# A change to a kernel

A Trainium2 kernel in Tile. Each change is traced through the code before it is run; then its result is given, and at the end why.

## The inputs

From the reference program:

~~~python
D_MODEL = 1024
BATCH = 1
SEQ = 512
DEPTH = 1
GM_WIDTH = D_MODEL // 2
GM_GROUPS = 8
GM_CHUNK = 128
DIL_PAIRS = ((128, 1), (512, 4), (2048, 16))
N_DIL = len(DIL_PAIRS)
HEADS_PER_GROUP = 8
HEAD_DIM = 64
ATT_WIDTH = HEADS_PER_GROUP * HEAD_DIM
N_ATT_HEADS = N_DIL * HEADS_PER_GROUP
ATT_BLOCK = 128
NEG_INF = -1e30
REL_BUCKETS = 32
REL_MAX_EXACT = 16
REL_MAX_DIST = 2048
N_EXPERTS = 32
TOP_K = 4
D_EXPERT = D_MODEL
SWIGLU_LIMIT = 7.0
SWIGLU_ALPHA = 1.702
MOE_BLOCK = 128
DN_ALPHA = (2 * DEPTH) ** 0.25
DN_BETA = (8 * DEPTH) ** -0.25
LN_EPS = 1e-5
UV_COLS = 2 * GM_WIDTH
QKV_COLS = N_DIL * 3 * ATT_WIDTH
GATE_COLS = 2 * D_MODEL
IN_COLS = UV_COLS + QKV_COLS + GATE_COLS
_first_inputs = first_inputs
_narrow_inputs = first_inputs
GRID_W = 64
CTX_LEN = 256
M_HEADS = 4
M_DH = 128
M_W = M_HEADS * M_DH
M_CHUNK = 128
CONV_W = 3
N_GATES = 4 * M_HEADS
A_HEADS = 8
A_KV = 2
A_REP = A_HEADS // A_KV
A_DH = 64
A_W = A_HEADS * A_DH
A_KVW = A_KV * A_DH
Q_BLOCK = 128
def setup_inputs(seed=0):
    out = dict(first_inputs(seed))
    for name, value in second_inputs(seed + 1).items():
        if name != "x":
            out[name + "_2"] = value
    return out
def setup_inputs(seed=0):
    import zlib
    import numpy as np
    out = dict(_drawn_inputs(seed))
    spreads = {}
    factors = {'conv_b_2': 64.0, 'mh_norm_w_2': 3.776}
    for name, (base, spread) in spreads.items():
        noise = np.random.default_rng([zlib.crc32(name.encode()), seed]).standard_normal(out[name].shape)
        drawn = base * np.exp(spread * noise) if base else spread * noise
        out[name] = __import__('jax').numpy.asarray(drawn.astype(out[name].dtype))
    for name, factor in factors.items():
        out[name] = (out[name] * factor).astype(out[name].dtype)
    return out
~~~

## The kernel

This version passes the check below. Parts that the changes do not touch are left out, as marked.

~~~python
import numpy as np
from contextlib import ExitStack
import concourse.bass as bass
import concourse.tile as tile
from concourse import mybir
F32 = mybir.dt.float32
F32R = mybir.dt.float32r
BF = mybir.dt.bfloat16
I32 = mybir.dt.int32
U32 = mybir.dt.uint32
AF = mybir.ActivationFunctionType
OP = mybir.AluOpType
AX = mybir.AxisListType
PSUM = bass.MemoryType.PSUM
DRAM = bass.MemoryType.DRAM
T = 512
D = 1024
NB = 4
# ... lines 19 to 25 left out
def rsqrt(E, v, n, iters=4, np_=128):
# ... lines 27 to 40 left out
def ln_stats(E, srcs, eps=1e-5, np_=128):
# ... lines 42 to 45 left out
        st = p.tile([128, len(pieces), 6], F32, tag=f"ln_st{len(pieces)}", name="ln_st", bufs=3)[0:np_]
# ... lines 47 to 51 left out
    return mv, rsqrt(E, v, n, np_=np_)
def split(E, hi, lo, src, lo_eng=None, hi_eng=None):
    (hi_eng or E.nc.scalar.copy)(hi, src)
    (lo_eng or E.nc.vector).tensor_tensor(lo, src, hi, OP.subtract)
def row_bcast(E, pool, col, name, add=0.0):
# ... lines 57 to 62 left out
        ps = E.ps.tile([128, 512], F32, tag="ps", name="ps")
# ... lines 64 to 72 left out
        raw = E.wraw.tile([128, 2, D], F32, tag="wraw", name="graw")
        raw2 = E.wraw.tile([128, 2, D], F32, tag="wraw", name="graw2")
# ... lines 75 to 81 left out
def load_split(E, src, lo_eng=None):
    nc = E.nc
    raw = E.wraw.tile([128, 2048], F32, tag="wraw", name="wraw")
    nc.sync.dma_start(raw, src)
    hi = E.whi.tile([128, 2048], F32R, tag="whi", name="whi")
    lo = E.whi.tile([128, 2048], F32R, tag="wlo", name="wlo")
    split(E, hi, lo, raw, lo_eng)
    return hi, lo
def mm3(E, ps, a, b, start, stop):
    mm = E.nc.tensor.matmul
    mm(ps, a[0], b[0], start=start, stop=False)
    mm(ps, a[0], b[1], start=False, stop=False)
    mm(ps, a[1], b[0], start=False, stop=stop)
def gemm_A(E, pieces, xh, xl, evac, kt=8):
    w = 2048 // kt
    for c, src in enumerate(pieces):
        hi, lo = load_split(E, src)
        hi = hi.rearrange("p (k n) -> p k n", k=kt)
        lo = lo.rearrange("p (k n) -> p k n", k=kt)
        for t in range(w // 128):
            ps = E.ps.tile([128, 512], F32, tag="ps", name="psA")
# ... lines 103 to 106 left out
def gemm_B(E, pieces, lhs, evac, kt=8, nb=NB):
    per = kt // 4
    for c in range(len(pieces) // per):
        pss = [E.ps.tile([128, 512], F32, tag="ps", name="psB") for _ in range(nb)]
        for q in range(per):
            hi, lo = load_split(E, pieces[c * per + q])
            hi = hi.rearrange("p (k n) -> p k n", k=4)
            lo = lo.rearrange("p (k n) -> p k n", k=4)
# ... lines 115 to 120 left out
def block1(E, a, x1_out):
    nc, tc = E.nc, E.tc
    with ExitStack() as ctx:
        ent = ctx.enter_context
        E.wraw = ent(tc.tile_pool(name="wraw", bufs=3))
        E.whi = ent(tc.tile_pool(name="whi", bufs=2))
        E.work = ent(tc.tile_pool(name="work1", bufs=2))
        ps = E.ps = ent(tc.tile_pool(name="ps1", bufs=8, space=PSUM))
        keep = ent(tc.tile_pool(name="keep1", bufs=1))
        dr = ent(tc.tile_pool(name="dr1", bufs=1, space=DRAM))
# ... lines 131 to 148 left out
            p = ps.tile([128, T], F32, tag="ps", name="pt")
            for b in range(NB):
                nc.tensor.transpose(p[:, b * 128:(b + 1) * 128], x[:, b, j * 128:(j + 1) * 128], E.ident)
            f = work.tile([128, T], F32, tag="hf", name="hf")
# ... lines 153 to 167 left out
        for hf in range(2):
            src = a["gm_b_s"]
# ... lines 170 to 173 left out
        gemm_B(E, [win[i] for i in range(0, 2)], lambda k, b: (hh[:, k, b * 128:b * 128 + 128], hl[:, k, b * 128:b * 128 + 128]), ev_v)
# ... lines 175 to 177 left out
        gemm_A(E, [win[i] for i in range(2, 4)], hh, hl, ev_u)
# ... lines 179 to 187 left out
        gemm_A(E, [win[i] for i in range(4, 8)], hh, hl, ev_ga)
# ... lines 189 to 191 left out
            p = ps.tile([128, NB, 128], F32, tag="ps", name="psg")
# ... lines 193 to 197 left out
            s = work.tile([128, NB, 128], F32, tag="hf", name="sg")
# ... lines 199 to 216 left out
        for g in range(3):
            kw = 256 if g == 0 else 128
            W = kw + 128
# ... lines 220 to 222 left out
            p = ps.tile([128, 512], F32, tag="ps", name="psb")
            nc.tensor.matmul(p[0:8, 0:256], rb[:, g * 8:g * 8 + 8], oh[:, g, :], start=True, stop=True)
            nd, top, st = ((129, 255, 1), (128, 127, 1), (32, 127, 4))[g]
# ... lines 226 to 228 left out
            src = bass.AP(scr.tensor, scr.offset + 127, [[W - 1, 128], [128 * W, 8], [1, kw]])
# ... lines 230 to 235 left out
        for g in range(3):
            base = 8 + 6 * g
# ... lines 238 to 246 left out
            def lhs(k, b):
# ... lines 248 to 253 left out
            for hp in range(4):
                po = ps.tile([128, 512], F32, tag="ps", name="po")
                for i in range(2):
                    h = 2 * hp + i
                    r = slice(64 * i, 64 * i + 64)
                    for u0, nu, nk in batches:
                        kw = nk * 128
                        S = ps.tile([128, nu, kw], F32, tag="ps", name="S")
                        for ui in range(nu):
                            u = u0 + ui
                            k0 = u * 128 + 128 - kw
# ... lines 265 to 268 left out
                        L = work.tile([128, nu, kw], F32, tag="L", name="L")
# ... lines 270 to 276 left out
                        pt = ps.tile([128, nu, nk, 128], F32, tag="ps", name="pt")
# ... lines 278 to 280 left out
                        PT = work.tile([128, nu, nk, 128], F32, tag="PT", name="PT")
# ... lines 282 to 290 left out
        late = tc.alloc_tile_pool(name="late1", bufs=1)
# ... lines 292 to 295 left out
                p = ps.tile([8, T], F32, tag="ps", name="pst")
# ... lines 297 to 315 left out
        bl = late.tile([128, 4, T], F32R, name="bl")
        for hp in range(4):
            for g in range(3):
                p = ps.tile([128, T], F32, tag="ps", name="pw")
# ... lines 320 to 323 left out
            split(E, bh[:, hp, :], bl[:, hp, :], OT[0][:, hp, :])
        gts = {}
        def ev_gb(t, p):
            gts[t] = late.tile([128, T], F32, tag="gt", name="gt", bufs=4)
            nc.scalar.activation(gts[t], p, AF.Sigmoid)
        def ev_b(t, p):
            gt = gts.pop(t)
            nc.vector.tensor_tensor(gt, gt, p, OP.mult)
            nc.gpsimd.tensor_tensor(mg[:, t, :], mg[:, t, :], gt, OP.add)
        for i in range(4):
            gemm_A(E, [win[26 + i]], hh, hl, lambda t, p: ev_gb(2 * i + t, p))
            if i % 2:
                gemm_A(E, [a["wbb"][i // 2]], bh, bl, lambda t, p: ev_b(4 * (i // 2) + t, p), kt=4)
        gemv(E, a["wada"], scb, mod, 16, 32, bada)
        late.release()
        apool.release()
        hpool.release()
        fin = ent(tc.tile_pool(name="fin1", bufs=1))
        mh = fin.tile([128, 8, T], F32R, name="mh")
        ml = fin.tile([128, 8, T], F32R, name="ml")
        for j in range(8):
            split(E, mh[:, j, :], ml[:, j, :], mg[:, j, :])
        E.work = fin
# ... lines 347 to 353 left out
        def ev_o(c, b, p):
            s = slice(c * 512, c * 512 + 512)
            t = work.tile([128, 512], F32, tag="hf", name="t")
            nc.vector.tensor_tensor(t, p, g1b[:, s], OP.mult)
            nc.vector.scalar_tensor_tensor(xr[:, b, s], xr[:, b, s], ALPHA, t, op0=OP.mult, op1=OP.add)
# ... lines 359 to 379 stand in the diff
        sh2b = row_bcast(E, pre, mod[:, 24:32], "sh2b")
        z = pre.tile([128, D], F32, name="z")
        nc.gpsimd.memset(z, 0.0)
        for b in range(NB):
            nc.scalar.dma_start(yd[b * 128:(b + 1) * 128, :], z)
        h2 = pre.tile([128, NB, D], F32, name="h2")
        h2T = pre.tile([128, 8, T], F32, name="h2T")
        wr = pre.tile([128, 8, 32], F32, name="wr")
        nc.scalar.dma_start(wr, a["wrouter"])
# ... lines 389 to 394 stand in the diff
            for hf in range(2):
                nc.scalar.dma_start(braw[32 * hf:32 * hf + 32, :], a["bexp"][:, m, :])
            nc.scalar.copy(btmp, braw)
            nc.vector.tensor_copy(ball[0:32, m, :], btmp[0:32, :])
# ... lines 399 to 404 stand in the diff
                for j in range(4):
                    nc.tensor.transpose(p[:, j, :], h2[:, b, (j4 * 4 + j) * 128:(j4 * 4 + j + 1) * 128], E.ident)
                nc.scalar.copy(h2T[:, j4 * 4:j4 * 4 + 4, b * 128:b * 128 + 128], p)
        A = pre.tile([128, NB, 64], F32, name="A")
        W = pre.tile([128, NB, 32], F32, name="W")
        for b in range(NB):
            p = ps.tile([128, 32], F32, tag="ps", name="pl")
# ... lines 412 to 423 left out
            nc.vector.tensor_scalar(e4, m8[:, 0:4], m8[:, 0:1], None, op0=OP.subtract)
            nc.scalar.activation(e4, e4, AF.Exp)
            nc.vector.tensor_reduce(s1[:, 0:1], e4, axis=AX.X, op=OP.add)
# ... lines 427 to 429 left out
            nc.vector.tensor_tensor(oh, E.iota[:, None, 0:32].to_broadcast([128, 4, 32]),
                                    f8[:, 0:4, None].to_broadcast([128, 4, 32]), OP.is_equal)
            nc.vector.tensor_reduce(A[:, b, 0:32], oh.rearrange("p j e -> p e j"), axis=AX.X, op=OP.add)
            nc.vector.tensor_copy(A[:, b, 32:64], A[:, b, 0:32])
            nc.vector.tensor_tensor(oh, oh, e4[:, :, None].to_broadcast([128, 4, 32]), OP.mult)
            nc.vector.tensor_reduce(W[:, b, :], oh.rearrange("p j e -> p e j"), axis=AX.X, op=OP.add)
# ... lines 436 to 442 stand in the diff
        p = ps.tile([128, 512], F32, tag="ps", name="pc2")
        for b in range(NB):
            nc.tensor.matmul(p[0:64, 0:1], A[:, b, :], E.ones[:, 0:1], start=(b == 0), stop=(b == NB - 1))
        nc.vector.tensor_copy(cs[:, 0:1], p[0:64, 0:1])
        nc.vector.scalar_tensor_tensor(cs[:, 1:2], cs[:, 0:1], 32.0, E.pidx32[0:64, :], op0=OP.mult, op1=OP.subtract)
# ... lines 448 to 454 stand in the diff
        p = ps.tile([128, 512], F32, tag="ps", name="po")
        nc.tensor.matmul(p[0:1, 0:32], E.pidx32[0:32, :], perm[0:32, :], start=True, stop=True)
        order = rt.tile([1, 32], I32, name="order")
        nc.vector.tensor_copy(order, p[0:1, 0:32])
        AT = pre.tile([32, 2, T], F32, name="AT")
        for i, src in enumerate((A, W)):
            p = ps.tile([32, T], F32, tag="ps", name="pat")
            for b in range(NB):
                nc.tensor.transpose(p[:, b * 128:b * 128 + 128], src[:, b, 0:32], E.ident)
            nc.vector.tensor_copy(AT[:, i, :], p)
        Ar = pre.tile([128, NB, 32], F32, name="Ar")
        Wr = rt.tile([128, NB, 32], F32, name="Wr")
        for i, dst in enumerate((Ar, Wr)):
            p = ps.tile([128, NB, 32], F32, tag="ps", name="par")
            for b in range(NB):
                nc.tensor.matmul(p[:, b, :], AT[:, i, b * 128:b * 128 + 128], perm[0:32, :], start=True, stop=True)
            nc.vector.tensor_copy(dst, p)
        posm = rt.tile([128, NB, 32], F32, name="posm")
        p = ps.tile([128, NB, 32], F32, tag="ps", name="pp")
        for b in range(NB):
            for c in range(b + 1):
                nc.tensor.matmul(p[:, b, :], E.triu1 if c == b else E.ones, Ar[:, c, :], start=(c == 0), stop=(c == b))
# ... lines 477 to 560 stand in the diff
            nc.sync.dma_start(pos, ovt[bass.DynSlice(it, 1)].rearrange("o p c -> p (o c)"))
            bc = wk.tile([64, 1], F32, tag="obc", name="obc", bufs=1)
            nc.sync.dma_start(bc, ovb[bass.DynSlice(it, 1)].rearrange("o p -> p o"))
            bcr = wk.tile([64, 1], F32R, tag="obcr", name="obcr", bufs=1)
            nc.vector.tensor_copy(bcr, bc)
# ... lines 566 to 574 stand in the diff
        lng = fin.tile([128, D], F32, name="lng2")
        lnb = fin.tile([128, D], F32, name="lnb2")
        nc.scalar.dma_start(lng, bcast_row(a["ln2_g"], D))
        nc.scalar.dma_start(lnb, bcast_row(a["ln2_b"], D))
# ... lines 579 to 610 stand in the diff
            k = 4 * hf + j
# ... lines 612 to 666 stand in the diff
    nc.scalar.dma_start(s2, bcast_row(a["c_2"], D))
    nc.scalar.activation(s2, s2, AF.Silu)
    sx = pool.tile([128, D], F32, name="sx2")
    nc.scalar.dma_start(sx, bcast_row(a["c_ctx_2"], D))
    nc.scalar.activation(sx, sx, AF.Silu)
    bm = pool.tile([128, 48], F32, name="bm2")
    nc.scalar.dma_start(bm, a["bmod2"])
    for c in range(12):
        raws = [E.wraw.tile([128, 2, D], F32, tag="wraw", name="graw") for _ in range(2)]
        for h in range(2):
            nc.sync.dma_start(raws[h], a["wmod2"][c, :, 2 * h:2 * h + 2, :])
        for i in range(4):
            for vec, dst in ((s2, E.mod2), (sx, E.modc)):
                if dst is E.modc and c >= 4:
# ... lines 681 to 689 left out
def transposed(E, src, nb, hh, hl, mul, add):
    nc = E.nc
    n = nb * 128
    for j in range(8):
        p = E.ps.tile([128, 512], F32, tag="ps", name="ptx")
        for b in range(nb):
            nc.tensor.transpose(p[:, b * 128:(b + 1) * 128], src[:, b, j * 128:(j + 1) * 128], E.ident)
        f = E.work.tile([128, 512], F32, tag="hf", name="hf")
        nc.vector.tensor_scalar(f[:, 0:n], p[:, 0:n], mul[:, j:j + 1], add[:, j:j + 1], op0=OP.mult, op1=OP.add)
        split(E, hh[:, j, :], hl[:, j, :], f[:, 0:n], lo_eng=nc.gpsimd)
def load_split_n(E, src, n):
    nc = E.nc
    raw = E.wraw.tile([128, 2048], F32, tag="wraw", name="wraw")
    nc.sync.dma_start(raw[:, 0:n], src)
    hi = E.whi.tile([128, 2048], F32R, tag="whi", name="whi")
    lo = E.whi.tile([128, 2048], F32R, tag="wlo", name="wlo")
    split(E, hi[:, 0:n], lo[:, 0:n], raw[:, 0:n])
    return hi, lo
def block2(E, a, x1):
    nc, tc = E.nc, E.tc
    with ExitStack() as ctx:
        ent = ctx.enter_context
        ps = E.ps = ent(tc.tile_pool(name="ps3", bufs=8, space=PSUM))
# ... lines 713 to 729 left out
        work = E.work = tc.alloc_tile_pool(name="work3", bufs=2)
        E.wraw = tc.alloc_tile_pool(name="wraw3", bufs=3)
# ... lines 732 to 734 left out
        E.whi = tc.alloc_tile_pool(name="whi3", bufs=2)
# ... lines 736 to 744 left out
        def conv(t, p, n, dst, scale=None):
# ... lines 746 to 752 left out
        def proj_A(pieces, sets):
            for c, src in enumerate(pieces):
                hi, lo = load_split(E, src)
                hi = hi.rearrange("p (k n) -> p k n", k=8)
                lo = lo.rearrange("p (k n) -> p k n", k=8)
                for t in range(2):
                    for xh, xl, n, ev in sets:
                        p = ps.tile([128, 512], F32, tag="ps", name="psA")
# ... lines 761 to 764 left out
        def proj_B(pieces, n, nb, evac):
            pss = [ps.tile([128, 512], F32, tag="ps", name="psB") for _ in range(nb)]
            for q in range(2):
                hi, lo = load_split_n(E, pieces[q], 4 * n)
                hi = hi[:, 0:4 * n].rearrange("p (k n) -> p k n", k=4)
                lo = lo[:, 0:4 * n].rearrange("p (k n) -> p k n", k=4)
# ... lines 771 to 798 left out
        E.work = tc.alloc_tile_pool(name="watt3", bufs=2)
# ... lines 800 to 804 left out
        E.wraw = tc.alloc_tile_pool(name="wraw3b", bufs=2)
        E.whi = tc.alloc_tile_pool(name="whi3b", bufs=2)
# ... lines 807 to 809 left out
            p = ps.tile([128, 512], F32, tag="ps", name="pm")
# ... lines 811 to 814 left out
        E.work = fin
# ... lines 816 to 831 left out
def mlstm(E, a, pool, qT, kT, v1, so, gt, hs):
    nc, ps, work = E.nc, E.ps, E.work
    L = 768
    GI = pool.tile([4, 2, L], F32, name="GI")
    GF = pool.tile([4, 2, L], F32, name="GF")
# ... lines 837 to 839 left out
            p = ps.tile([4, 512], F32, tag="ps", name="pg")
# ... lines 841 to 843 left out
    X = pool.tile([4, 2, L], F32, name="X")
    nc.vector.scalar_tensor_tensor(X, GF, -1.0, GF, op0=OP.mult, op1=OP.max)
    nc.scalar.activation(X, X, AF.Exp, scale=-1.0)
    nc.scalar.activation(X, X, AF.Ln, bias=1.0)
    nc.vector.scalar_tensor_tensor(GF, GF, 0.0, X, op0=OP.min, op1=OP.subtract)
# ... lines 849 to 855 left out
    al = pool.tile([4, 2, 6], F32, name="al")
# ... lines 857 to 859 left out
    for i in range(6):
        for d in range(2):
            c = steps[d][i] * 128
            lo, hi = c, c + 128
# ... lines 864 to 873 left out
    nc.scalar.activation(Bc, Bc, AF.Exp, scale=-1.0)
    WI = pool.tile([4, 2, 512], F32, name="WI")
    Wr = GF
# ... lines 877 to 890 left out
    p = ps.tile([128, 48], F32, tag="ps", name="pdc")
# ... lines 892 to 895 left out
    for qi, src in enumerate((GI, WI, Bc, Wr)):
        p = ps.tile([128, 2, 6, 4], F32, tag="ps", name="pcl")
# ... lines 898 to 910 left out
        p = ps.tile([128, 4, 128], F32, tag="ps", name="pkn")
# ... lines 912 to 916 left out
        p = ps.tile([128, 4, 128], F32, tag="ps", name="pS")
# ... lines 918 to 926 left out
                p = ps.tile([128, 4, 128], F32, tag="ps", name="pA")
# ... lines 928 to 936 left out
                    p1 = ps.tile([128, 2, 129], F32, tag="ps", name="p1")
                    p2 = ps.tile([128, 2, 129], F32, tag="ps", name="p2")
# ... lines 939 to 960 left out
                    p = ps.tile([128, 2, 129], F32, tag="ps", name="pU")
# ... lines 962 to 994 left out
    t = work.tile([128, 8, 2, 16], F32, tag="rt", name="rt")
# ... lines 996 to 1002 left out
    t2 = work.tile([128, 8, 2, 16], F32, tag="rt", name="rt2")
# ... lines 1004 to 1007 left out
    nc, ps, work = E.nc, E.ps, E.work
# ... lines 1009 to 1016 left out
    pk = [ps.tile([128, 512], F32, tag="ps", name="pk") for _ in range(2)]
# ... lines 1018 to 1029 left out
        p = ps.tile([128, 4, 128], F32, tag="ps", name="pq")
# ... lines 1031 to 1034 left out
        po = ps.tile([128, 512], F32, tag="ps", name="po")
# ... lines 1036 to 1038 left out
                s1 = ps.tile([128, 512], F32, tag="ps", name="s1")
                s2 = ps.tile([128, 512], F32, tag="ps", name="s2")
# ... lines 1041 to 1055 left out
                    pt = ps.tile([128, 4, 128], F32, tag="ps", name="pt")
# ... lines 1057 to 1091 left out
    pf = tk.tile([128, nh, 16], BF, tag="pf", name="pf")
# ... lines 1093 to 1117 left out
    nc.vector.tensor_reduce(gs, g, axis=AX.X, op=OP.add)
    nc.vector.reciprocal(gs, gs)
    nc.vector.tensor_tensor(g, g, gs[:, :, None].to_broadcast([128, nh, 16]), OP.mult)
def peer(E, a, x1, out):
    nc, tc = E.nc, E.tc
    mod = E.mod2
    with ExitStack() as ctx:
        ent = ctx.enter_context
        dr = ent(tc.tile_pool(name="dr4", bufs=1, space=DRAM))
        keep = ent(tc.tile_pool(name="keep4", bufs=1))
        ps = E.ps = tc.alloc_tile_pool(name="ps4", bufs=8, space=PSUM)
# ... lines 1129 to 1132 left out
        E.offs, E.iota16 = offb[:, 0:2], offb[:, 2:3]
# ... lines 1134 to 1140 left out
        xd = dr.tile([T, D], F32, name="xd")
        tk = ent(tc.tile_pool(name="tk4", bufs=1))
        e12 = tk.tile([128, NB, 2, 8, 16], F32, name="e12")
        gw = tk.tile([128, NB, 8, 16], F32, name="gw")
        pre = tc.alloc_tile_pool(name="pre4", bufs=1, side="right")
        E.work = pre
        E.wraw = tc.alloc_tile_pool(name="wraw4", bufs=2, side="right")
        E.whi = tc.alloc_tile_pool(name="whi4", bufs=2, side="right")
# ... lines 1149 to 1151 left out
        ix = pre.tile([128, NB, 16, 16], U32, name="ix")
        order = (2, 3, 1, 0)
# ... lines 1154 to 1156 left out
            p = ps.tile([128, 512], F32, tag="ps", name="ptx")
# ... lines 1158 to 1169 left out
                p = ps.tile([128, 512], F32, tag="ps", name="psA")
# ... lines 1171 to 1175 left out
                p = ps.tile([128, NB, 128], F32, tag="ps", name="psc")
# ... lines 1177 to 1264 left out
            p = ps.tile([128, 4, 128], F32, tag="ps", name="pT")
# ... lines 1266 to 1272 left out
                    p = ps.tile([128, 4, 128], F32, tag="ps", name="pG")
# ... lines 1274 to 1288 left out
        ps = E.ps = ent(tc.tile_pool(name="ps5", bufs=2, space=PSUM))
        psy = ent(tc.tile_pool(name="psy4", bufs=1, space=PSUM))
        dn = tc.alloc_tile_pool(name="dn4", bufs=2, side="right")
        E.wraw = tc.alloc_tile_pool(name="wraw5", bufs=3, side="right")
        E.whi = tc.alloc_tile_pool(name="whi5", bufs=3, side="right")
        Gv = G.rearrange("t a c -> t (a c)")
        y = [[psy.tile([128, 512], F32, name=f"y{b}{n}") for n in range(2)] for b in range(3)]
        NC = 32
# ... lines 1297 to 1300 left out
        def v_part(c, cT, n, b):
            if b == 0:
                vw[n] = load_split5(E, a["pv"][c, n], 2 + n)
            hi, lo = vw[n]
            for i in range(4):
                st, sp = c == 0 and i == 0, c == NC - 1 and i == 3
# ... lines 1307 to 1311 left out
        def s_part(c, w, b):
            pS = ps.tile([128, 512], F32, tag="ps", name="pS")
            for k in range(8):
                hi, lo = w[k // 4][0][:, k % 4, :], w[k // 4][1][:, k % 4, :]
# ... lines 1316 to 1333 left out
            p = ps.tile([128, 4, m], F32, tag="ps", name="pc")
# ... lines 1335 to 1378 left out
def load_split5(E, src, i):
    nc = E.nc
    raw = E.wraw.tile([128, 2048], F32, tag="wraw", name="wraw")
    nc.sync.dma_start(raw, src)
    hi = E.whi.tile([128, 2048], F32R, tag="whi", name="whi")
    lo = E.whi.tile([128, 2048], F32R, tag="wlo", name="wlo")
    split(E, hi, lo, raw, lo_eng=nc.vector if i == 0 else nc.gpsimd)
    return hi.rearrange("p (k n) -> p k n", k=4), lo.rearrange("p (k n) -> p k n", k=4)
def ln_apply(E, out, src, g, b, np_=128):
# ... lines 1388 to 1397 left out
def constants():
# ... lines 1399 to 1406 left out
    s4 = np.zeros((4, 4, 128), np.float32)
# ... lines 1408 to 1419 left out
    pos = np.stack([t // 64, t % 64], 2).astype(np.float32)
# ... lines 1421 to 1450 left out
def prep(inp):
# ... lines 1452 to 1479 left out
    for hf in range(2):
        for q in range(2):
            for c, w in ((4 * hf + q, wg), (4 * hf + 2 + q, wu), (8 + 2 * hf + q, wd)):
                we[:, c] = w[:, q, :, :, hf, :].transpose(0, 2, 1, 3)
    o["wexp"] = we.reshape(32, 12, 128, 2048)
# ... lines 1485 to 1504 left out
    o["pu"] = np.stack(piece_B(f["peer_u_2"][0].T, 0, 16384)).reshape(32, 2, 128, 2048)
# ... lines 1506 to 1512 left out
def setup(E, ctx, a):
    nc, tc = E.nc, E.tc
    ent = ctx.enter_context
    E.const = ent(tc.tile_pool(name="const", bufs=1))
    E.small = ent(tc.tile_pool(name="small", bufs=2))
    E.ident = E.const.tile([128, 128], F32, name="ident")
    nc.scalar.dma_start(E.ident, a["c_ident"])
    E.ones = E.const.tile([128, 128], F32, name="ones")
    nc.gpsimd.memset(E.ones, 1.0)
    E.magic = E.const.tile([128, 1], I32, name="magic")
    nc.gpsimd.memset(E.magic, 0x5f3759e0)
    for n, sh in (("triu1", [128, 128]), ("iota", [128, 512]), ("pidx32", [128, 1]), ("caps", [32, 1]),
                  ("tokid", [128, NB, 2])):
        load_const(E, a, E.const, n, sh)
# ... lines 1527 to 1542 stand in the diff
    arrs = prep(inputs)
    nc = _bacc.Bacc("TRN2", target_bir_lowering=False, num_devices=1)
    aps = {}
# ... lines 1546 to 1555 left out
~~~

## The check

Each version is built for the chip and then run in the instruction-level simulator with its race detector on. The run must end, and the outputs must be finite and agree with the reference within bounds. A version can fail by a data race, a semaphore race, a deadlock, NaN or inf, wrong values, a read of memory that it has not written, or a refusal by the build. The simulator fills memory that was never written with NaN and refuses most reads of bytes that still belong to an earlier tile. Tile gives a tile its slot at its first write; tiles of one tag take their slots in the order in which the code first writes them, while other ready work may be reordered; a deadlock over slots is found when the kernel is built. The race detector takes semaphore waits and drains, with what follows from them, as order. Queue order serves between TensorE's matmuls and transposes, except in the row-tile case below; on another engine it does not order a compute instruction's write after an earlier compute instruction's read, whatever the distance. It also counts as data races, when nothing orders them, two engines on one PSUM bank and 32-partition quadrant, reads included; two matmuls from different row tiles of one tiling mode into one bank and quadrant; and two Pool instructions in which different Q7 cores both read or both write the same 16 partitions, the cores being counted from each operand's start partition. A wait on an engine's compute instruction covers its earlier compute instructions. Most reads of SBUF or PSUM bytes last written under another tensor's name are refused, padding included.

## Change 1, to the kernel above

~~~diff
--- before.py
+++ after.py
@@ -359,21 +359,22 @@
         gemm_B(E, [a["wout"][i] for i in range(4)], lambda k, b: (mh[:, k, b * 128:b * 128 + 128], ml[:, k, b * 128:b * 128 + 128]), ev_o)
         for b in range(NB):
             ln_apply(E, x1_out[:, b, :], xr[:, b, :], lng, lnb)
-CAPS = [384, 256, 256] + [128] * 29
+CAPS = [384, 192, 192] + [128] * 9 + [64] * 20
 NOV = 64
 def moe(E, a, x1):
     nc, tc = E.nc, E.tc
     mod = E.mod
     with ExitStack() as ctx:
         ent = ctx.enter_context
-        ps = E.ps = ent(tc.tile_pool(name="ps2", bufs=6, space=PSUM))
+        ps = E.ps = ent(tc.tile_pool(name="ps2", bufs=4, space=PSUM))
         pt = ent(tc.tile_pool(name="pt2", bufs=2, space=PSUM))
         dr = ent(tc.tile_pool(name="dr2", bufs=1, space=DRAM))
         rt = ent(tc.tile_pool(name="rt2", bufs=1))
         E.wraw = ent(tc.tile_pool(name="wraw2", bufs=4))
-        E.whi = ent(tc.tile_pool(name="whi2", bufs=3))
+        E.whi = ent(tc.tile_pool(name="whi2", bufs=4))
         h2d = dr.tile([T, D], F32, name="h2d")
         yd = dr.tile([T, D], F32, name="yd")
+        xd = dr.tile([T, D], F32, name="xd2")
         pre = tc.alloc_tile_pool(name="pre2", bufs=1)
         E.work = pre
         sc2b = row_bcast(E, pre, mod[:, 32:40], "sc2b", add=1.0)
@@ -389,6 +390,8 @@
         br = pre.tile([128, 32], F32, name="br")
         nc.scalar.dma_start(br, bcast_row(a["b_router"], 32))
         ball = rt.tile([64, 3, D], F32R, name="ball")
+        fold = rt.tile([128, 64], F32, name="fold")
+        nc.vector.tensor_tensor(fold, E.ident[:, 0:64], E.ident[:, 64:128], OP.add)
         for m in range(3):
             braw = pre.tile([64, D], F32, tag="braw", name="braw", bufs=2)
             btmp = pre.tile([64, D], F32R, tag="btmp", name="btmp", bufs=2)
@@ -399,6 +402,7 @@
             nc.vector.tensor_tensor(ball[32:64, m, :], braw[32:64, :], btmp[32:64, :], OP.subtract)
         for b in range(NB):
             ln_apply(E, h2[:, b, :], x1[:, b, :], sc2b, sh2b)
+            nc.scalar.dma_start(xd[b * 128:(b + 1) * 128, :], x1[:, b, :])
             nc.scalar.dma_start(h2d[b * 128:(b + 1) * 128, :], h2[:, b, :])
             for j4 in range(2):
                 p = ps.tile([128, 4, 128], F32, tag="ps", name="p")
@@ -436,7 +440,7 @@
         p = ps.tile([128, 512], F32, tag="ps", name="pc")
         for b in range(NB):
             nc.tensor.matmul(p[0:64, 0:32], E.ones[:, 0:64], A[:, b, 0:32], start=(b == 0), stop=(b == NB - 1))
-        cs = pre.tile([64, 8], F32, name="cs")
+        cs = rt.tile([64, 8], F32, name="cs")
         key = pre.tile([64, 32], F32, name="key")
         nc.vector.tensor_scalar(key, p[0:64, 0:32], 32.0, None, op0=OP.mult)
         nc.vector.tensor_tensor(key, key, E.iota[0:64, 0:32], OP.subtract)
@@ -448,7 +452,7 @@
         gt = pre.tile([64, 32], F32, name="gt")
         nc.vector.tensor_scalar(gt, key, cs[:, 1:2], None, op0=OP.is_gt)
         nc.vector.tensor_reduce(cs[:, 2:3], gt, axis=AX.X, op=OP.add)
-        perm = pre.tile([64, 32], F32, name="perm")
+        perm = rt.tile([64, 32], F32, name="perm")
         nc.vector.tensor_scalar(perm, E.iota[0:64, 0:32], cs[:, 2:3], None, op0=OP.is_equal)
         permr = rt.tile([64, 32], F32R, name="permr")
         nc.vector.tensor_copy(permr, perm)
@@ -477,84 +481,95 @@
         nc.vector.scalar_tensor_tensor(posm.rearrange("p a b -> p (a b)"), p.rearrange("p a b -> p (a b)"), 1.0,
                                        Ar.rearrange("p a b -> p (a b)"), op0=OP.add, op1=OP.mult)
         nc.vector.tensor_scalar(posm, posm, -1.0, None, op0=OP.add)
-        p = ps.tile([128, 512], F32, tag="ps", name="pn")
-        nc.tensor.matmul(p[0:32, 0:1], perm[0:32, :], cs[0:32, 0:1], start=True, stop=True)
-        oc = pre.tile([32, 8], F32, name="oc")
-        nc.vector.tensor_tensor(oc[:, 0:1], p[0:32, 0:1], E.caps, OP.subtract)
-        o4 = pre.tile([32, 4], F32, name="o4")
-        nc.vector.tensor_tensor(o4, oc[:, 0:1].to_broadcast([32, 4]), E.iota[0:32, 0:512:128], OP.is_gt)
-        nc.vector.tensor_reduce(oc[:, 1:2], o4, axis=AX.X, op=OP.add)
-        p = ps.tile([128, 512], F32, tag="ps", name="pn2")
-        nc.tensor.matmul(p[0:32, 0:1], E.triu1[0:32, 0:32], oc[:, 1:2], start=True, stop=True)
-        nc.vector.tensor_copy(oc[:, 2:3], p[0:32, 0:1])
-        nc.vector.tensor_tensor(oc[:, 3:4], oc[:, 2:3], oc[:, 1:2], OP.add)
-        p = ps.tile([128, 512], F32, tag="ps", name="pn3")
-        nc.tensor.matmul(p[0:1, 0:1], E.ones[0:32, 0:1], oc[:, 1:2], start=True, stop=True)
-        nov = rt.tile([1, 1], I32, name="nov")
-        nc.vector.tensor_copy(nov, p[0:1, 0:1])
-        osel = pre.tile([32, NOV], F32, name="osel")
-        otmp = pre.tile([32, NOV], F32, name="otmp")
-        nc.vector.tensor_scalar(osel, E.iota[0:32, 0:NOV], oc[:, 2:3], None, op0=OP.is_ge)
-        nc.vector.tensor_scalar(otmp, E.iota[0:32, 0:NOV], oc[:, 3:4], None, op0=OP.is_lt)
-        nc.vector.tensor_tensor(osel, osel, otmp, OP.mult)
-        nc.vector.tensor_scalar(otmp, E.iota[0:32, 0:NOV], oc[:, 2:3], 128.0, op0=OP.subtract, op1=OP.mult)
-        nc.vector.tensor_scalar(otmp, otmp, E.caps, -1.0, op0=OP.add, op1=OP.mult)
-        nc.vector.tensor_tensor(otmp, otmp, osel, OP.mult)
-        PT = pre.tile([32, 2, T], F32, name="PT")
-        for i, src in enumerate((posm, Wr)):
-            p = ps.tile([32, T], F32, tag="ps", name="ppt")
-            for b in range(NB):
-                nc.tensor.transpose(p[:, b * 128:b * 128 + 128], src[:, b, :], E.ident)
-            nc.vector.tensor_copy(PT[:, i, :], p)
-        ovt = dr.tile([NOV, 128, 8], F32, name="ovt")
-        ovs = pre.tile([128, NOV, 8], F32, name="ovs")
-        for i in range(2):
-            for b in range(NB):
-                p = ps.tile([128, NOV], F32, tag="ps", name="pov")
-                nc.tensor.matmul(p, PT[:, i, b * 128:b * 128 + 128], osel, start=True, stop=(i == 1))
-                if i == 0:
-                    nc.tensor.matmul(p, E.ones[0:32, :], otmp, start=False, stop=True)
-                nc.vector.tensor_copy(ovs[:, :, 4 * i + b], p)
-        nc.scalar.dma_start(ovt.rearrange("n p c -> p n c"), ovs)
-        p = ps.tile([64, 128], F32, tag="ps", name="ppm")
-        nc.tensor.transpose(p[0:32, 0:64], perm, E.ident[0:64, 0:64])
-        permT = pre.tile([32, 64], F32, name="permT")
-        nc.vector.tensor_copy(permT, p[0:32, 0:64])
-        p = ps.tile([64, 512], F32, tag="ps", name="pbs")
-        nc.tensor.matmul(p[:, 0:NOV], permT, osel, start=True, stop=True)
-        bsel = pre.tile([64, NOV], F32, name="bsel")
-        nc.vector.tensor_copy(bsel, p[:, 0:NOV])
-        ovb = dr.tile([NOV, 64], F32, name="ovb")
-        nc.scalar.dma_start(ovb.rearrange("n p -> p n"), bsel)
-        p = ps.tile([64, 512], F32, tag="ps", name="pbe")
-        nc.tensor.matmul(p[0:1, 0:NOV], E.pidx32[0:32, :], bsel[0:32, :], start=True, stop=True)
-        oe = pre.tile([1, NOV], I32, name="oe")
-        nc.vector.tensor_copy(oe, p[0:1, 0:NOV])
-        ove = dr.tile([NOV, 1], I32, name="ove")
-        nc.scalar.dma_start(ove.rearrange("n o -> o n"), oe)
         pre.release()
+        E.xpool.release()
         wk = tc.alloc_tile_pool(name="wk2", bufs=2)
         E.work = wk
         env = Env()
-        env.__dict__.update(ps=ps, pt=pt, wk=wk, h2d=h2d, yd=yd, ball=ball)
-        front = {}
-        blocks = [(r, j) for r in range(32) for j in range(CAPS[r] // 128)]
-        def do_front(i):
-            r, j = blocks[i]
-            front[i] = moe_front(E, env, posm[:, :, r], Wr[:, :, r], 128 * j)
-        for i in range(2):
-            do_front(i)
-        nxt = 2
-        i = 0
-        for r in range(32):
-            n = CAPS[r] // 128
-            while nxt < min(i + n + 1, len(blocks)):
-                do_front(nxt)
-                nxt += 1
-            rv = nc.sync.value_load(order[0:1, r:r + 1], min_val=0, max_val=31)
-            moe_expert(E, env, lambda c: a["wexp"][bass.DynSlice(rv, 1), c].rearrange("o p n -> p (o n)"),
-                       [front.pop(i + q) for q in range(n)], permr[:, r:r + 1])
-            i += n
+        env.__dict__.update(ps=ps, pt=pt, wk=wk, h2d=h2d, yd=yd, ball=ball, fold=fold, piece=0)
+        ovt = dr.tile([NOV, 128, 8], F32, name="ovt")
+        ovb = dr.tile([NOV, 64], F32, name="ovb")
+        ove = dr.tile([NOV, 1], I32, name="ove")
+        nov = rt.tile([1, 1], I32, name="nov")
+        def overflow():
+            p = pt.tile([128, 512], F32, tag="pt", name="pn")
+            nc.tensor.matmul(p[0:32, 0:1], perm[0:32, :], cs[0:32, 0:1], start=True, stop=True)
+            oc = rt.tile([32, 8], F32, name="oc")
+            nc.vector.tensor_tensor(oc[:, 0:1], p[0:32, 0:1], E.caps, OP.subtract)
+            o4 = rt.tile([32, 4], F32, name="o4")
+            nc.vector.tensor_tensor(o4, oc[:, 0:1].to_broadcast([32, 4]), E.iota[0:32, 0:512:128], OP.is_gt)
+            nc.vector.tensor_reduce(oc[:, 1:2], o4, axis=AX.X, op=OP.add)
+            p = pt.tile([128, 512], F32, tag="pt", name="pn2")
+            nc.tensor.matmul(p[0:32, 0:1], E.triu1[0:32, 0:32], oc[:, 1:2], start=True, stop=True)
+            nc.vector.tensor_copy(oc[:, 2:3], p[0:32, 0:1])
+            nc.vector.tensor_tensor(oc[:, 3:4], oc[:, 2:3], oc[:, 1:2], OP.add)
+            p = pt.tile([128, 512], F32, tag="pt", name="pn3")
+            nc.tensor.matmul(p[0:1, 0:1], E.ones[0:32, 0:1], oc[:, 1:2], start=True, stop=True)
+            nc.vector.tensor_copy(nov, p[0:1, 0:1])
+            osel = rt.tile([32, NOV], F32, name="osel")
+            otmp = rt.tile([32, NOV], F32, name="otmp")
+            nc.vector.tensor_scalar(osel, E.iota[0:32, 0:NOV], oc[:, 2:3], None, op0=OP.is_ge)
+            nc.vector.tensor_scalar(otmp, E.iota[0:32, 0:NOV], oc[:, 3:4], None, op0=OP.is_lt)
+            nc.vector.tensor_tensor(osel, osel, otmp, OP.mult)
+            nc.vector.tensor_scalar(otmp, E.iota[0:32, 0:NOV], oc[:, 2:3], 128.0, op0=OP.subtract, op1=OP.mult)
+            nc.vector.tensor_scalar(otmp, otmp, E.caps, -1.0, op0=OP.add, op1=OP.mult)
+            nc.vector.tensor_tensor(otmp, otmp, osel, OP.mult)
+            PT = wk.tile([128, D], F32, tag="xg", name="PT")[0:32].rearrange("p (a b) -> p a b", a=2)
+            for i, src in enumerate((posm, Wr)):
+                p = pt.tile([32, T], F32, tag="pt", name="ppt")
+                for b in range(NB):
+                    nc.tensor.transpose(p[:, b * 128:b * 128 + 128], src[:, b, :], E.ident)
+                nc.vector.tensor_copy(PT[:, i, :], p)
+            ovs = wk.tile([128, D], F32, tag="xg", name="ovs")[:, 0:8 * NOV].rearrange("p (n c) -> p n c", c=8)
+            for i in range(2):
+                for b in range(NB):
+                    p = pt.tile([128, NOV], F32, tag="pt", name="pov")
+                    nc.tensor.matmul(p, PT[:, i, b * 128:b * 128 + 128], osel, start=True, stop=(i == 1))
+                    if i == 0:
+                        nc.tensor.matmul(p, E.ones[0:32, :], otmp, start=False, stop=True)
+                    nc.vector.tensor_copy(ovs[:, :, 4 * i + b], p)
+            nc.scalar.dma_start(ovt.rearrange("n p c -> p n c"), ovs)
+            p = pt.tile([64, 128], F32, tag="pt", name="ppm")
+            nc.tensor.transpose(p[0:32, 0:64], perm, E.ident[0:64, 0:64])
+            permT = rt.tile([32, 64], F32, name="permT")
+            nc.vector.tensor_copy(permT, p[0:32, 0:64])
+            p = pt.tile([64, 512], F32, tag="pt", name="pbs")
+            nc.tensor.matmul(p[:, 0:NOV], permT, osel, start=True, stop=True)
+            bsel = rt.tile([64, NOV], F32, name="bsel")
+            nc.vector.tensor_copy(bsel, p[:, 0:NOV])
+            nc.scalar.dma_start(ovb.rearrange("n p -> p n"), bsel)
+            p = pt.tile([64, 512], F32, tag="pt", name="pbe")
+            nc.tensor.matmul(p[0:1, 0:NOV], E.pidx32[0:32, :], bsel[0:32, :], start=True, stop=True)
+            oe = rt.tile([1, NOV], I32, name="oe")
+            nc.vector.tensor_copy(oe, p[0:1, 0:NOV])
+            nc.scalar.dma_start(ove.rearrange("n o -> o n"), oe)
+        def blocks(cap):
+            return [(i, min(128, cap - i)) for i in range(0, cap, 128)]
+        def stream(st, ranks, ahead):
+            fronts = lambda r: [moe_front(E, env, st, posm[:, :, r], Wr[:, :, r], i, n) for i, n in blocks(CAPS[r])]
+            fr = fronts(ranks[0])
+            for j, r in enumerate(ranks):
+                rv = nc.sync.value_load(order[0:1, r:r + 1], min_val=0, max_val=31)
+                nxt = None
+                for q, _ in enumerate(moe_expert(E, env, st, lambda c: a["wexp"][bass.DynSlice(rv, 1), c].rearrange("o p (k n) -> p (o k) n", k=4),
+                                                 fr, permr[:, r:r + 1])):
+                    if q == ahead and j + 1 < len(ranks):
+                        nxt = fronts(ranks[j + 1])
+                    yield
+                fr = nxt
+        nbig = sum(c > 64 for c in CAPS)
+        big, small = stream("", range(nbig), 8), stream("s", range(nbig, 32), 5)
+        per = [5] * 12 + [2] * 24 + [1.22] * 1000
+        owed = 0.0
+        for k, _ in enumerate(big):
+            owed += per[k]
+            while owed >= 1:
+                next(small, None)
+                owed -= 1
+            if k == 12:
+                overflow()
+        for _ in small:
+            pass
         nv = nc.values_load(nov[0:1, 0:1], min_val=0, max_val=NOV)
         with tc.For_i(0, nv, 1) as it:
             pos = wk.tile([128, 8], F32, tag="opos", name="opos", bufs=1)
@@ -566,9 +581,12 @@
             oe1 = wk.tile([1, 1], I32, tag="oe1", name="oe1", bufs=1)
             nc.sync.dma_start(oe1, ove[bass.DynSlice(it, 1)])
             rv = nc.sync.value_load(oe1[0:1, 0:1], min_val=0, max_val=31)
-            f = moe_front(E, env, pos[:, 0:4], pos[:, 4:8], 0)
-            moe_expert(E, env, lambda c: a["wexp"][bass.DynSlice(rv, 1), c].rearrange("o p n -> p (o n)"), [f], bcr)
+            f = moe_front(E, env, "", pos[:, 0:4], pos[:, 4:8], 0)
+            for _ in moe_expert(E, env, "", lambda c: a["wexp"][bass.DynSlice(rv, 1), c].rearrange("o p (k n) -> p (o k) n", k=4),
+                                [f], bcr):
+                pass
         wk.release()
+        x1 = new_x1(E)
         fin = tc.alloc_tile_pool(name="fin2", bufs=1)
         E.work = fin
         g2b = row_bcast(E, fin, mod[:, 40:48], "g2b")
@@ -579,32 +597,42 @@
         for b in range(NB):
             y = fin.tile([128, D], F32, tag="y", name="y", bufs=2)
             nc.scalar.dma_start(y, yd[b * 128:(b + 1) * 128, :])
+            nc.sync.dma_start(x1[:, b, :], xd[b * 128:(b + 1) * 128, :])
             nc.vector.tensor_tensor(y, y, g2b, OP.mult)
             nc.vector.scalar_tensor_tensor(y, x1[:, b, :], ALPHA, y, op0=OP.mult, op1=OP.add)
             ln_apply(E, x1[:, b, :], y, lng, lnb)
         fin.release()
-def moe_front(E, env, pos, w, base):
+    return x1
+def moe_front(E, env, st, pos, w, base, n=128):
     nc, wk = E.nc, env.wk
     sel = wk.tile([128, NB, 128], F32, tag="sel", name="sel", bufs=1)
-    nc.vector.tensor_tensor(sel, E.iota[:, None, base:base + 128].to_broadcast([128, NB, 128]),
-                            pos[:, :, None].to_broadcast([128, NB, 128]), OP.is_equal)
+    for i in range(128 // n):
+        nc.vector.tensor_tensor(sel[:, :, i * n:i * n + n], E.iota[:, None, base:base + n].to_broadcast([128, NB, n]),
+                                pos[:, :, None].to_broadcast([128, NB, n]), OP.is_equal)
     p = env.pt.tile([128, 8], F32, tag="pt", name="pm")
     for b in range(NB):
         nc.tensor.matmul(p[:, 0:2], sel[:, b, :], E.tokid[:, b, :], start=(b == 0), stop=(b == NB - 1))
     for b in range(NB):
         nc.tensor.matmul(p[:, 2:3], sel[:, b, :], w[:, b:b + 1], start=(b == 0), stop=(b == NB - 1))
-    m = wk.tile([128, 4], F32, tag="m", name="m", bufs=4)
+    m = wk.tile([128, 4], F32, tag="m" + st, name="m", bufs=6)
     nc.vector.tensor_copy(m[:, 0:3], p[:, 0:3])
-    ix = wk.tile([128, 2], I32, tag="ix", name="ix", bufs=4)
+    ix = wk.tile([128, 2], I32, tag="ix" + st, name="ix", bufs=6)
     nc.vector.tensor_copy(ix[:, 0:1], m[:, 0:1])
     nc.vector.scalar_tensor_tensor(ix[:, 1:2], m[:, 1:2], -4096.0, m[:, 0:1], op0=OP.mult, op1=OP.add)
-    sx = wk.tile([128, 1], I32, tag="sx", name="sx", bufs=4)
+    sx = wk.tile([128, 1], I32, tag="sx" + st, name="sx", bufs=6)
     nc.vector.tensor_scalar(sx, ix[:, 1:2], 4096.0, None, op0=OP.add)
-    xg = wk.tile([128, D], F32, tag="xg", name="xg", bufs=2)
-    nc.gpsimd.indirect_dma_start(out=xg, out_offset=None, in_=env.h2d,
-                                 in_offset=bass.IndirectOffsetOnAxis(ap=ix[:, 0:1], axis=0))
-    xh = wk.tile([128, 8, 128], F32R, tag="xh", name="xh", bufs=4)
-    xl = wk.tile([128, 8, 128], F32R, tag="xl", name="xl", bufs=4)
+    xg = wk.tile([128, D], F32, tag="xg", name="xg")
+    nc.gpsimd.indirect_dma_start(out=xg[0:n], out_offset=None, in_=env.h2d,
+                                 in_offset=bass.IndirectOffsetOnAxis(ap=ix[0:n, 0:1], axis=0))
+    if n == 64:
+        xp = wk.tile([128, 8, 2, 64], F32R, tag="xp" + st, name="xp", bufs=2 if st else 1)
+        q = env.pt.tile([128, 8, 64], F32, tag="pt", name="px")
+        for k in range(8):
+            nc.tensor.transpose(q[:, k, :], xg[0:64, k * 128:k * 128 + 128], E.ident[0:64, 0:64])
+        split(E, xp[:, :, 0, :], xp[:, :, 1, :], q)
+        return xp, None, sx, m
+    xh = wk.tile([128, 8, 128], F32R, tag="xh", name="xh", bufs=3)
+    xl = wk.tile([128, 8, 128], F32R, tag="xl", name="xl", bufs=3)
     for hf in range(2):
         q = env.pt.tile([128, 4, 128], F32, tag="pt", name="px")
         for j in range(4):
@@ -612,55 +640,102 @@
             nc.tensor.transpose(q[:, j, :], xg[:, k * 128:k * 128 + 128], E.ident)
         split(E, xh[:, 4 * hf:4 * hf + 4, :], xl[:, 4 * hf:4 * hf + 4, :], q)
     return xh, xl, sx, m
-def moe_expert(E, env, src, fr, bsel):
+def moe_expert(E, env, st, src, fr, bsel):
     nc, wk, ps = E.nc, env.wk, env.ps
     n = len(fr)
     bl = bsel.to_broadcast([64, 128])
-    def product(lhs, c, m, hf):
-        out = [ps.tile([128, 512], F32, tag="ps", name="pe") for _ in range(n)]
+    packed = [f[1] is None for f in fr]
+    def product(lhs, c, m, hf, out):
         for i in range(n):
-            nc.tensor.matmul(out[i], bl, env.ball[:, m, hf * 512:hf * 512 + 512], start=True, stop=False)
+            out.append(ps.tile([128, 512], F32, tag="ps" + st, name="pe", bufs=2 if st else 4))
+        def half(i, hi, lo, k0):
+            for k2 in range(2):
+                k = k0 + k2
+                if packed[i]:
+                    l = lhs[i][0][:, k].rearrange("p a b -> p (a b)")
+                    nc.tensor.matmul(out[i], l, hi[:, k2, :], start=(k == 0), stop=False)
+                    nc.tensor.matmul(out[i], l, lo[:, k2, :], start=False, stop=(k == 7))
+                else:
+                    mm3(E, out[i], (lhs[i][0][:, k, :], lhs[i][1][:, k, :]), (hi[:, k2, :], lo[:, k2, :]), k == 0, k == 7)
+                if k == 0:
+                    r = 64 if packed[i] else 128
+                    nc.tensor.matmul(out[i][0:r], bl[:, 0:r], env.ball[:, m, hf * 512:hf * 512 + 512],
+                                     start=False, stop=False)
         for q in range(2):
-            hi, lo = load_split(E, src(c + q))
-            hi = hi.rearrange("p (k n) -> p k n", k=4)
-            lo = lo.rearrange("p (k n) -> p k n", k=4)
-            for i in range(n):
-                for k4 in range(4):
-                    k = 4 * q + k4
-                    mm3(E, out[i], (lhs[i][0][:, k, :], lhs[i][1][:, k, :]), (hi[:, k4, :], lo[:, k4, :]),
-                        False, k == 7)
-        return out
+            raw = E.wraw.tile([128, 4, 512], F32, tag="wraw", name="wraw")
+            nc.sync.dma_start(raw, src(c + q))
+            for h2 in range(2):
+                hi = E.whi.tile([128, 2, 512], F32R, tag="whi", name="whi")
+                lo = E.whi.tile([128, 2, 512], F32R, tag="wlo", name="wlo")
+                env.piece += 1
+                split(E, hi, lo, raw[:, 2 * h2:2 * h2 + 2, :], nc.gpsimd if env.piece % 3 == 0 else None)
+                for i in range(n):
+                    half(i, hi, lo, 4 * q + 2 * h2)
+            if q == 0:
+                yield
+    def folded(p):
+        raw = wk.tile([128, 512], F32, tag="raw", name="raw")
+        nc.scalar.copy(raw, p)
+        q = env.pt.tile([128, 4, 64], F32, tag="pt", name="pf")
+        for j in range(4):
+            nc.tensor.matmul(q[:, j, :], raw[:, j * 128:j * 128 + 128], env.fold, start=True, stop=True)
+        return q.rearrange("p a b -> p (a b)")
     acts = []
     for i in range(n):
-        acts.append((wk.tile([128, 8, 128], F32R, tag="ah", name="ah", bufs=3),
-                     wk.tile([128, 8, 128], F32R, tag="al", name="al", bufs=3)))
+        if packed[i]:
+            acts.append((wk.tile([128, 8, 2, 64], F32R, tag="ap" + st, name="ap", bufs=1),))
+        else:
+            acts.append((wk.tile([128, 8, 128], F32R, tag="ah", name="ah", bufs=3),
+                         wk.tile([128, 8, 128], F32R, tag="al", name="al", bufs=3)))
     for hf in range(2):
-        pg = product(fr, 4 * hf, 0, hf)
+        pg = []
+        yield from product(fr, 4 * hf, 0, hf, pg)
         gs = []
         for i in range(n):
-            g = wk.tile([128, 512], F32, tag="g", name="g", bufs=3)
-            nc.vector.tensor_scalar(g, pg[i], 7.0, None, op0=OP.min)
+            w = 256 if packed[i] else 512
+            g = wk.tile([128, w], F32, tag=f"g{w}" + st, name="g", bufs=3 if w == 512 else 1)
+            nc.vector.tensor_scalar(g, folded(pg[i]) if packed[i] else pg[i], 7.0, None, op0=OP.min)
             s = wk.tile([128, 512], F32, tag="s", name="s", bufs=1)
-            nc.scalar.activation(s, g, AF.Sigmoid, scale=1.702)
-            nc.gpsimd.tensor_tensor(g, g, s, OP.mult)
+            nc.scalar.activation(s[:, 0:w], g, AF.Sigmoid, scale=1.702)
+            nc.gpsimd.tensor_tensor(g, g, s[:, 0:w], OP.mult)
             gs.append(g)
-        pu = product(fr, 4 * hf + 2, 1, hf)
+        yield
+        pu = []
+        yield from product(fr, 4 * hf + 2, 1, hf, pu)
         for i in range(n):
-            u = wk.tile([128, 512], F32, tag="u", name="u", bufs=2)
-            nc.vector.tensor_scalar(u, pu[i], 7.0, -7.0, op0=OP.min, op1=OP.max)
+            w = 256 if packed[i] else 512
+            u = wk.tile([128, 512], F32, tag="u", name="u", bufs=2)[:, 0:w]
+            nc.vector.tensor_scalar(u, folded(pu[i]) if packed[i] else pu[i], 7.0, -7.0, op0=OP.min, op1=OP.max)
             nc.vector.scalar_tensor_tensor(u, u, 1.0, gs[i], op0=OP.add, op1=OP.mult)
-            q = env.pt.tile([128, 4, 128], F32, tag="pt", name="pa")
-            for j in range(4):
-                nc.tensor.transpose(q[:, j, :], u[:, j * 128:j * 128 + 128], E.ident)
-            split(E, acts[i][0][:, 4 * hf:4 * hf + 4, :], acts[i][1][:, 4 * hf:4 * hf + 4, :], q)
-    ys = [wk.tile([128, D], F32, tag="ys", name="ys", bufs=3) for _ in range(n)]
+            s4 = slice(4 * hf, 4 * hf + 4)
+            if packed[i]:
+                split(E, acts[i][0][:, s4, 0, :], acts[i][0][:, s4, 1, :], u.rearrange("p (a b) -> p a b", a=4))
+            else:
+                q = env.pt.tile([128, 4, 128], F32, tag="pt", name="pa")
+                for j in range(4):
+                    nc.tensor.transpose(q[:, j, :], u[:, j * 128:j * 128 + 128], E.ident)
+                split(E, acts[i][0][:, s4, :], acts[i][1][:, s4, :], q)
+        yield
+    ys = [wk.tile([128, D], F32, tag="ys" + st, name="ys", bufs=2 if st else 3) for _ in range(n)]
     for hf in range(2):
-        pd = product(acts, 8 + 2 * hf, 2, hf)
+        pd = []
+        yield from product(acts, 8 + 2 * hf, 2, hf, pd)
         for i in range(n):
-            nc.scalar.activation(ys[i][:, hf * 512:hf * 512 + 512], pd[i], AF.Copy, scale=fr[i][3][:, 2:3])
+            s = slice(hf * 512, hf * 512 + 512)
+            wt = fr[i][3]
+            if packed[i]:
+                t = wk.tile([64, 512], F32, tag="t", name="t", bufs=1)
+                nc.scalar.activation(t, pd[i][64:128], AF.Copy, scale=wt[64:128, 2:3])
+                nc.vector.scalar_tensor_tensor(ys[i][0:64, s], pd[i][0:64], wt[0:64, 2:3], t, op0=OP.mult, op1=OP.add)
+            else:
+                nc.scalar.activation(ys[i][:, s], pd[i], AF.Copy, scale=wt[:, 2:3])
+        if hf == 0:
+            yield
     for i in range(n):
-        nc.gpsimd.indirect_dma_start(out=env.yd, out_offset=bass.IndirectOffsetOnAxis(ap=fr[i][2][:, 0:1], axis=0),
-                                     in_=ys[i], in_offset=None, bounds_check=T - 1, oob_is_err=False, compute_op=OP.add)
+        r = 64 if packed[i] else 128
+        nc.gpsimd.indirect_dma_start(out=env.yd, out_offset=bass.IndirectOffsetOnAxis(ap=fr[i][2][0:r, 0:1], axis=0),
+                                     in_=ys[i][0:r], in_offset=None, bounds_check=T - 1, oob_is_err=False, compute_op=OP.add)
+    yield
 def mod2_gemv(E, a, pool):
     nc = E.nc
     s2 = pool.tile([128, D], F32, name="s2")
@@ -1527,16 +1602,20 @@
     E.mod = E.const.tile([128, 48], F32, name="mod")
     E.mod2 = E.const.tile([128, 48], F32, name="mod2")
     E.modc = E.const.tile([128, 16], F32, name="modc")
+def new_x1(E):
+    E.xpool = E.tc.alloc_tile_pool(name="x1p", bufs=1, side="right")
+    return E.xpool.tile([128, NB, D], F32, name="x1")
 def body(tc, a, out):
     with ExitStack() as ctx:
         E = Env()
         E.nc, E.tc = tc.nc, tc
         setup(E, ctx, a)
-        x1 = E.const.tile([128, NB, D], F32, name="x1")
+        x1 = new_x1(E)
         block1(E, a, x1)
-        moe(E, a, x1)
+        x1 = moe(E, a, x1)
         block2(E, a, x1)
         peer(E, a, x1, out)
+        E.xpool.release()
 def kernel(**inputs):
     import concourse.bacc as _bacc
     from concourse.bass_utils import run_bass_kernel_spmd as _run
~~~

### Trace

1. Hunks in order.
 - `CAPS` becomes 384, 192, 192, nine of 128, twenty of 64. PSUM pool `ps2` drops to 4 buffers; `whi2` rises to 4; DRAM `xd2` is added.
 - `fold` [128,64] is added in `rt`.
 - x1 is saved to `xd`.
 - `cs` and `perm` move from `pre` to `rt`.
 - The overflow tables move into `overflow()`, on `pt` banks and `xg` slots. `xpool` is released. Two generator streams replace the expert loop.
 - The dynamic loop calls the new functions. A fresh x1 is made and reloaded from `xd`.
 - `moe_front` and `moe_expert` gain a packed 64-token form.
 - `new_x1` puts x1 in a right-side pool.

2. Counts. CAPS has 3+9+20 = 32 entries, and `nbig` = 12. Yields of `moe_expert`: each gate/up half gives 4, so indices 0–7. The down half 0 gives 8 and 9, the down half 1 gives 10, and the last yield is 11. Big has 144 steps. `per` holds 1036 entries, so no index error. Small has 20·12 = 240; owed is 60+48+108·1.22 = 239.76, and `for _ in small` takes the rest. `k == 12` is reached, so `nov` is written before `values_load`.

3. PSUM banks. Tag `ps` has 4, `pss` 2 (from `bufs=2 if st else 4`) and `pt` 2, which makes 8 of 8. The widest tiles, `q` [128,8,64] and `pe` [128,512] in fp32, are each 2 KiB. All fit.

4. SBUF in bytes during `wk`. sel 2048; m/ix/sx in two tags of six 1152; xg 8192; xp 4096; xps 8192; xh and xl 24576; raw 4096; ap and aps 8192; ah and al 24576; g512 6144; g256 pair 2048; s and t 4096; u 4096; ys 12288; yss 8192; loop tiles 128. Sum 122112. wraw is 4·8192 = 32768, and whi/wlo 2·4·4096 = 32768. `rt`: ball 12288 plus fold, perm, permr, cs, order, Wr, posm, nov and the overflow tiles, about 15360. Constants: ident, ones and triu1 1536, iota 2048, the rest about 576. The total is about 207168 against 212992, from the Trainium skill's figure of about 208 KiB usable. Some 5.8 KB remains for `small`, whose visible tile is `ln_st` (3·64 bytes); its other tiles are in left-out lines. x1 (16384) would not fit, but `E.xpool.release()` stands before `wk`. Narrow, yet nothing printed exceeds it.

5. Pool order. x1p is the first right-side pool. In moe, `pre` and then x1p go, and they lie on different sides. `new_x1(E)` follows `wk.release()`. Peer's right pools come after x1p, and x1p is released after `peer`. Does anything read the old x1 after release? `ln_apply` and the `xd` store precede it. The final read uses the new tile, whose four slices are loaded by `nc.sync.dma_start(x1[:, b, :], xd[...])` before `scalar_tensor_tensor`. Each byte has a writer under the new name.

6. Slots, rank 0, n=3. Fronts take xh slots 0,1,2. Next fronts are traced at index 8, while the last reads of `fr[..][0:2]` were traced by index 7 (up, half 1). So three slots suffice. `m` and `sx` live longer: 3 current plus 2 next = 5 of 6. `ah` uses 3 of 3. `g512` holds 3 until the up step. For ranks 1 and 2, one 128 block and one 64 block: `xp` bufs 1, where rank 2's xp is written at index 8 of rank 1, after its last read. `ap` bufs 1 is rewritten in rank 2's up step, after rank 1's down reads.

7. Small stream slots. At index 5 the next xps is made while the current one is still needed; 2 buffers cover it. `aps` 1 and `g256s` 1 are consumed before the next write. Shared tags `sel`, `raw`, `u`, `s`, `t`, `xg` and `wraw` never stay live over a yield: the yield in `product` follows both h2 passes. In `overflow`, PT and ovs are two xg tiles with two slots, and no other xg is made there. Could PSUM `pe` jam? n=3 in 4 banks: the second product's second tile needs pg[0] evacuated, and that evacuation is already traced. Program order is itself a feasible schedule, so no cycle arises.

8. Packed arithmetic. `sel[:, :, i*n:i*n+n]` is written for i=0,1, so all 128 columns are filled; rows 64–127 of m duplicate rows 0–63. The gather fills xg[0:64], and the transposes read only xg[0:64], K=64 with a [64,64] identity into [128,64]. `xp[:, k]` flattens to 128 columns, hi tokens then lo tokens. Matmuls with hi and then lo give (xh·W) in rows 0–63 and (xl·W) in rows 64–127. Fold: out[m,n] = Σ raw[p, j·128+m]·fold[p,n] = raw[n]+raw[n+64], transposed. That gives feature-major [128,4,64], which matches `acts[:, 4hf+j]`. No transpose is missing.

9. Accumulation bits. The first matmul into each `out[i]` is now the k=0 data matmul with `start=True` over 128 rows by 512 columns; the `start=False` bias follows, after mm3 or both packed matmuls. The skill's PSUM page says a write without `first_mm` adds where the bit is set, so the bias adds. For packed tiles it goes to rows 0–63 only, so the fold counts it once. Row tiles: the bias has K=64 at row 0 and the others K=128, not two different row tiles of one mode. In folded `q`, each start clears the bank's bits, but every j group is already complete and its data stays.

10. Down projection. `activation(t, pd[i][64:128], scale=wt[64:128])`: input and scalar both start at partition 64 and the output at 0; ScalarE may read PSUM. VectorE then takes one PSUM tensor, pd[0:64], and SBUF t, which is legal. It depends on t, so the engines are ordered on the bank. The scatter uses 64 rows, with unselected ones at 4096, out of bounds and skipped.

11. Overflow values. Excess up to 512−64 = 448 is covered by thresholds 0,128,256,384. Tables subtract caps+128k, and the dynamic front takes base 0, n=128. The `caps` array is built in left-out lines. `perm`, `cs`, `posm` and `Wr` all sit in `rt`, so they outlive `pre`. ovt, ovb and ove are wholly stored before the loop.

12. Remaining accesses. `o p (k n) -> p (o k) n` merges a size-1 axis and gives [128,4,512], the shape of raw. GpSimd splits touch only SBUF. The two streams' scatter-adds both name `yd`, and Tile tracks that tensor. `rv` is rebound only after its expert's generator ends, so the lambda keeps the right value.

13. Weighing. No certain fault appears. The residual risks are the tight SBUF total of step 4 (H) and unseen lines such as `caps` (F). The riskiest new access is the wt read on partitions 64–127, closed by the duplicated `sel` loop filling those rows. The forecast is a pass.

Verdict before the run: it passes the check (chance of passing: 82 in 100).

### Result

The version passed the check.

## Why change 1 passed

A near version deadlocked:

~~~text
DeadlockException: Deadlock detected!
Tile m_6242 (needed by I-6243, InstTensorCopy from kernel.py::618) is waiting for a slot of tag 'm' (without tag= or offset=, a tile's tag is its name) of pool 'wk2' (bufs=4); all of that tag's slots are held by m_4399, m_4437, m_4475, m_6203.
Tile sel_6747 (needed by I-6748, InstTensorTensor from kernel.py::610) is waiting for a slot of tag 'sel' (without tag= or offset=, a tile's tag is its name) of pool 'wk2' (bufs=1); all of that tag's slots are held by sel_6315.
[cut]
~~~

From that version to this one:

~~~diff
--- before.py
+++ after.py
@@ -615,10 +615,10 @@
     for b in range(NB):
         nc.tensor.matmul(p[:, 2:3], sel[:, b, :], w[:, b:b + 1], start=(b == 0), stop=(b == NB - 1))
-    m = wk.tile([128, 4], F32, tag="m" + st, name="m", bufs=4)
+    m = wk.tile([128, 4], F32, tag="m" + st, name="m", bufs=6)
     nc.vector.tensor_copy(m[:, 0:3], p[:, 0:3])
-    ix = wk.tile([128, 2], I32, tag="ix" + st, name="ix", bufs=4)
+    ix = wk.tile([128, 2], I32, tag="ix" + st, name="ix", bufs=6)
     nc.vector.tensor_copy(ix[:, 0:1], m[:, 0:1])
     nc.vector.scalar_tensor_tensor(ix[:, 1:2], m[:, 1:2], -4096.0, m[:, 0:1], op0=OP.mult, op1=OP.add)
-    sx = wk.tile([128, 1], I32, tag="sx" + st, name="sx", bufs=4)
+    sx = wk.tile([128, 1], I32, tag="sx" + st, name="sx", bufs=6)
     nc.vector.tensor_scalar(sx, ix[:, 1:2], 4096.0, None, op0=OP.add)
     xg = wk.tile([128, D], F32, tag="xg", name="xg")
~~~

The place that could most easily jam is the slot count of the small tiles that `moe_front` returns. In the big stream `stream("", range(nbig), 8)` builds the next rank's fronts at index 8, inside the first down product. At that point the current rank's `m` tiles are still to be read by `scale=wt[:, 2:3]`, and its `sx` tiles by the final scatter.

Rank 0 has cap 384, so three fronts. Rank 1 has cap 192, so two. Five `m` and five `sx` tiles are therefore live together. `bufs=6` holds them.

The near version had `bufs=4`. Its message fits: m_4399, m_4437 and m_4475 are likely rank 0's, m_6203 rank 1's first, and m_6242 rank 1's second, waiting in the copy into `m`. Rank 0's down evacuations are later than that copy in the code. Later work may run first when it is ready, so that order alone does not block them; likely they wait on other slots held behind the blocked copy, and the four slots do not come free. The message does not say what holds sel_6315; likely it is the jam behind the blocked copy.

The kernel before the change also had four slots. Its `nxt < min(i + n + 1, len(blocks))` built only one front ahead, so at most 3 + 1 = 4 were live.

The rule comes from the check's text and the message: a tile waits for a slot at its first write, in code order for its tag. The counts come from the code.

On a chip. No chip run of this version is shown, and a pass in the simulator leaves that open.

The trace in hindsight. The forecast was right. Step 6 decided it: "3 current plus 2 next = 5 of 6" is the exact count, and the near version shows four slots jam. The SBUF sum of step 4, 207168 bytes of about 208 KiB, recounts correctly; it left out the unseen tiles of `small`, and the pass settles that the build finds room. Step 11 rested on the left-out array behind `caps`; the pass shows no wrong value for the tested inputs, but not how many dynamic trips ran.

To carry over. When fronts are built for a whole next expert instead of one block ahead, add the current and next block counts for every tile that is read only at the end, and compare the worst adjacent pair with that tag's `bufs`.
